# A change to a kernel

A Trainium2 kernel in raw Bass. Each change is traced through the code before it is run; then its result is given, and at the end why.

## The inputs

From the reference program:

~~~python
D_MODEL = 1024
BATCH = 1
SEQ = 512
DEPTH = 1
DEC_BATCH = 8
DEC_SEQ = 1
PAST_LEN = 2048
PAGE_SIZE = 128
D_RNN = 1280
RNN_BLOCKS = 16
RNN_BW = D_RNN // RNN_BLOCKS
CONV_W = 4
LRU_C = 8.0
N_HEADS = 16
N_KV = 4
HEAD_DIM = 64
GROUP = N_HEADS // N_KV
WINDOW = 128
ROPE_THETA = 10000.0
Q_W = N_HEADS * HEAD_DIM
KV_W = N_KV * HEAD_DIM
PEER_HEADS = 8
N_KEYS = 128
N_EXPERTS = N_KEYS * N_KEYS
PEER_DK = 256
PEER_DHALF = PEER_DK // 2
PEER_TOPK = 16
PEER_HK = PEER_HEADS * PEER_TOPK
PEER_CHUNK = 64
EPS = 1e-6
NEG = -1e30
IN_SPLITS = [D_RNN, 2 * D_RNN, 2 * D_RNN + Q_W, 2 * D_RNN + Q_W + KV_W,
             2 * D_RNN + Q_W + 2 * KV_W, 2 * D_RNN + Q_W + 2 * KV_W + D_MODEL]
D_IN = 2 * D_RNN + Q_W + 2 * KV_W + 2 * D_MODEL
kernel_name = "hybrid_rglru_swa_peer_decode_step"
~~~

The reference program's inputs, by name, type and shape:

~~~text
x_prompt: float32 [1, 512, 1024]
x_sample: float32 [8, 1, 1024]
state_conv: float32 [1, 8, 3, 1280]
state_rnn: float32 [1, 8, 1280]
cache_win_k: float32 [1, 8, 128, 4, 64]
cache_win_v: float32 [1, 8, 128, 4, 64]
c_prompt: float32 [1, 1024]
c_sample: float32 [8, 1024]
g_norm1: float32 [1, 1024]
g_norm2: float32 [1, 1024]
g_final: float32 [1024]
w_mod: float32 [1, 1024, 6144]
b_mod: float32 [1, 6144]
w_in: float32 [1, 1024, 6144]
conv_w: float32 [1, 4, 1280]
conv_b: float32 [1, 1280]
w_a: float32 [1, 16, 80, 80]
b_a: float32 [1, 1280]
w_i: float32 [1, 16, 80, 80]
b_i: float32 [1, 1280]
lam: float32 [1, 1280]
w_rnn_out: float32 [1, 1280, 1024]
sinks: float32 [1, 16]
w_attn_out: float32 [1, 1024, 1024]
w_out: float32 [1, 1024, 1024]
w_pq: float32 [1, 1024, 2048]
sub_keys: float32 [1, 8, 2, 128, 128]
u_tab: float32 [1, 16384, 1024]
v_tab: float32 [1, 16384, 1024]
~~~

## The kernel

This version passes the check below. Parts that the changes do not touch are left out, as marked.

~~~python
from contextlib import ExitStack
import concourse.bass as bass
from concourse import mybir
F32 = mybir.dt.float32
F32R = mybir.dt.float32r
U32 = mybir.dt.uint32
BF16 = mybir.dt.bfloat16
ALU = mybir.AluOpType
ACT = mybir.ActivationFunctionType
AX = mybir.AxisListType
P = 128
D = 1024
SEQ = 512
NB = 8
N = SEQ + NB
DC = D // P
# ... lines 17 to 21 left out
NH, NKV, HD = 16, 4, 64
G = NH // NKV
HH = HD // 2
KVW = NKV * HD
TILES = SEQ // P
# ... lines 27 to 29 left out
PH, NKEYS, TOPK = 8, 128, 16
NCOND = 1 + NB
EPS = 1e-6
PAST, THETA = 2048, 10000.0
SLOT = 8
UPLACES = 9
# ... lines 36 to 38 left out
BAND = [list(range((P * j) // RBW * RBW // P, (-(-P * (j + 1) // RBW) * RBW - 1) // P + 1)) for j in range(RC)]
# ... lines 40 to 53 left out
CT = 2
CP = CT * P
W = CP + NB
TOK = (CP, W)
# ... lines 58 to 61 left out
for _name, _w in (("ident", P), ("ones", P), ("mask", 2 * P), ("iota", TOPK), ("gsel", NKV), ("turn", P), ("sel16", P),
# ... lines 63 to 66 left out
PIECE_COLS = {"band": 6 * P, "rnn": RC * P, "keys": 4 * P}
OWN, EXTRA = 5, 6
SLOTW = RC * P
NACC = 5
STEPS = CT * NKV
NO, PIECE_NO, LAST, FIRST = {}, {}, {}, {}
# ... lines 73 to 78 stand in the diff
NMODS = 6 * DC // 4
MODS = {"first": [("mod", 0), ("mod", 1)], "second": [("mod", 2), ("mod", 3)] + [("modT", i) for i in range(4)],
        ("xr", 2): [("mod", 4)], ("xr", 4): [("modT", 4)], ("xr", 6): [("mod", 5)], ("xr", 8): [("modT", 5)],
        ("v", CT - 1): [("mod", 6)], ("band", RC - 1): [("modT", 6), ("mod", 7)], ("turn", QK_THEN[-2]): [("modT", 7)],
        "scores": [("mod", 8)], ("o", 0): [("modT", 8), ("mod", 9)], ("o", 1): [("modT", 9)],
        "norm": [("mod", 10), ("mod", 11)], "rows": [("modT", 10), ("modT", 11)]}
def _plan():
    def product(ch, name, i=0, pieces=(), cost=0.0):
        NO[ch, name, i] = len(NO)
        COST.append(cost)
        for p in pieces:
            key = (ch,) + p
            if key not in PIECE_NO:
                PIECE_NO[key] = len(PIECE_NO)
                FIRST[key] = len(NO) - 1
            LAST[key] = len(NO)
    def mods(ch, place):
        for what, i in MODS.get(place, ()) if ch == 0 else ():
# ... lines 97 to 103 left out
    def chunk(ch):
# ... lines 105 to 119 left out
        for c in QK_THEN:
            block(ch, "qk", c)
            product(ch, "turn", last, (), 0.45)
            mods(ch, ("turn", last))
            last = c
        product(ch, "turn", last, (), 0.45)
        mods(ch, "scores")
        block(ch, "gr", 0)
        product(ch, "s", 0, (), 0.9)
        product(ch, "s", 1, (), 0.9)
        block(ch, "gr", 1)
        for i in range(STEPS):
            for kb in range(0 if ch or i >= NKV else 1, 2):
                product(ch, "t", 2 * i + kb, (), 1.0)
            if i + 1 < STEPS:
                product(ch, "s", 2 * i + 2, (), 0.9)
                product(ch, "s", 2 * i + 3, (), 0.9)
            for c in GR_AT[i]:
# ... lines 138 to 143 stand in the diff
            mods(ch, ("rnn", c))
            if ch and c in SAMPLE_AT:
                product(ch, "sample", SAMPLE_AT[c], (), SAMPLE_COST[SAMPLE_AT[c]])
        block(ch, "gate_a", 0)
# ... lines 148 to 153 left out
        product(ch, "norm", 1, (), 3.5)
        mods(ch, "norm")
        for i in range(2 * (CT + ch)):
            product(ch, "rowsx", i, (), 1.0)
        mods(ch, "rows")
        for pair in range(PH // 2):
            for c in range(4 * pair, 4 * pair + 4):
                block(ch, "pq", c)
                if ch == 0 and c == 1:
                    product(0, "first", 0, (("keys", 0),), 0.5)
            for t in range(CT + ch):
                product(ch, "keys", (CT + ch) * pair + t, (("keys", pair),), 0.9)
            for i in range(0 if pair else 2 * (CT + ch)):
                product(ch, "rowsh", i, (), 1.0)
            if pair == 1:
                if ch:
                    product(ch, "spread", 0, (), 0.9)
# ... lines 171 to 177 stand in the diff
    mods(0, "second")
    for ch in range(2):
        chunk(ch)
_plan()
PIECES = sorted(PIECE_NO, key=PIECE_NO.get)
SPLIT_NO = {p: n for n, p in enumerate(q for q in PIECES if q[0] == 0 and q[1] in ("gate_r", "gate_a", "attn", "out"))}
# ... lines 184 to 186 left out
def _slots():
    slot, nth, after, last, count, place = {}, {}, {}, {}, {}, [0, 0]
    for p in PIECES:
        late = int(FIRST[p] >= PEER_FROM)
        if p == (0, "keys", 0):
            place[1] = place[0] % (OWN + EXTRA) + 1
        s = place[late] % (OWN if late else OWN + EXTRA)
        place[late] += 1
        slot[p], after[p] = s, last.get(s, 0)
        count[s] = count.get(s, 0) + 1
# ... lines 197 to 200 left out
HEADS = TILES * PH
GROUPS = 2 * HEADS
# ... lines 203 to 211 left out
FIRST_GROUP = [next(g for g, (head, _, _) in enumerate(GROUP) if head == h) for h in range(HEADS + 1)]
# ... lines 213 to 218 left out
U_SLOTS = V_SLOTS = SLOT * (GROUPS + 1)
U_QUARTERS = U_SLOTS // 2
QUAD = 4
# ... lines 222 to 224 left out
def _limits(parts):
    limits = []
    share = [4 + len(slots) for slots in V_AT]
    for (lo, hi), quarters in (((PEER_FROM, HALF_WAY), HALF_QUARTER), ((HALF_WAY, NPRODUCTS), LAST_QUARTER - HALF_QUARTER)):
        total, spent, at = sum(COST[lo:hi]), 0.0, lo
# ... lines 230 to 239 left out
def _v_slots():
    quarters, done, k = [], 0, 0
    window = PARTS * 2 * PH * CT
    while done < V_SLOTS:
        early = V_FIRST * max(0, min(k, V_TURN) - V_LAG) + V_SECOND * max(0, min(k, window) - V_TURN)
        before = V_FIRST * (V_TURN - V_LAG) + V_SECOND * (window - V_TURN)
# ... lines 246 to 255 left out
QUARTERS = len(V_AT) + SUMS_LAG + 1
TILE_AT = [next(k for k, slots in enumerate(V_AT) if SLOT * last + SLOT - 1 in slots) + SUMS_LAG for last in LAST_GROUP]
V_FROM = [next(k for k, slots in enumerate(V_AT) if SLOT * g in slots) for g in range(GROUPS + 1)]
NWEIGHTS, NINDEX, NTURN, NNAMES = 26, 3, 3, 4
# ... lines 260 to 267 stand in the diff
U_FILLS = [len(range(j, U_SLOTS, UPLACES)) for j in range(SLOT)]
U_LAST = [range(j, U_SLOTS, UPLACES)[-1] for j in range(SLOT)]
A_H = 0
A_XC = A_H + 2 * CW
# ... lines 272 to 275 left out
A_U = A_RING + OWN * SLOTW
A_V = A_U + UPLACES * D
A_HCUR = A_V + SLOT * D
A_Y = A_HCUR + 2 * D
A_SPREAD = A_Y + 4 * D
A_TURN = A_SPREAD + NTURN * SLOT * 32
# ... lines 282 to 295 left out
def peer_program(nc, X, Wd, O):
    ctx = ExitStack()
    with ctx:
        def sb(name, shape, dt=F32):
            return ctx.enter_context(nc.sbuf_tensor(name, shape, dt))
        def sem(name):
            return ctx.enter_context(nc.semaphore(name))
        def rounded(name, at, n):
            with ExitStack() as place:
                if at:
                    place.enter_context(nc.sbuf_tensor(name + "_before", [P, at], F32))
                return place.enter_context(nc.sbuf_tensor(name, [P, n], F32R))[:, :].rearrange("p (k n) -> p k n", k=DC)
# ... lines 308 to 312 left out
        def packed(name, at, n):
            with ExitStack() as place:
                place.enter_context(nc.sbuf_tensor(name + "_before", [P, at], F32))
                return place.enter_context(nc.sbuf_tensor(name, [P, n], BF16))[:, :]
# ... lines 317 to 320 left out
        mod = sb("mod", [P, 6 * DC, NCOND])
# ... lines 322 to 330 left out
        with ExitStack() as place:
            h_banks = [place.enter_context(nc.psum_tensor(f"h_bank{i}", [P, 2, 512], F32)) for i in range(2)]
# ... lines 333 to 338 left out
        def area(a, n, c=None):
            v = arena[:, a:a + n]
            return v if c is None else v.rearrange("p (c n) -> p c n", c=c)
# ... lines 342 to 347 left out
        ident, ones = cst("ident"), cst("ones")
# ... lines 349 to 385 left out
        pq = [area(A_PQ0, CW, DC), area(A_H, CW, DC)]
        spill = [area(A_SPILL, 512), area(A_SPILL + 512, 512), area(A_GEL, 512)]
        h_later = [area(A_XC, D), area(A_XC + D, D)]
# ... lines 389 to 395 stand in the diff
        ysum, xin, gt2p, gfin = [area(A_Y + i * D, D) for i in range(4)]
        spread = [area(A_SPREAD + i * SLOT * 32, SLOT * 32) for i in range(NTURN)]
        apart = [area(A_TURN + i * 2 * P, 2 * P) for i in range(2)]
# ... lines 399 to 416 left out
        s_c, s_par, s_x, s_const, s_const2, s_conv0 = [sem(n) for n in ("s_c", "s_par", "s_x", "s_const", "s_const2", "s_conv0")]
        s_cs, s_xres, s_kc, s_vc = sem("s_cs"), sem("s_xres"), sem("s_kc"), sem("s_vc")
        s_w = [sem(f"s_w{i}") for i in range(OWN + EXTRA)]
        s_ready = sem("s_ready")
        s_free = [sem(f"s_free{i}") for i in range(NACC)]
        s_d, s_a = sem("s_d"), sem("s_a")
        s_sig0, s_cond = sem("s_sig0"), sem("s_cond")
        s_h = sem("s_h")
        s_sq = sem("s_sq")
        s_hi, s_lo, s_hhi, s_hlo, s_ohi, s_olo = [sem(n) for n in ("s_hi", "s_lo", "s_hhi", "s_hlo", "s_ohi", "s_olo")]
        s_tap, s_cv, s_conv = sem("s_tap"), sem("s_cv"), sem("s_conv")
        s_elam, s_lam = sem("s_elam"), sem("s_lam")
        s_tanh, s_decay, s_var, s_root = sem("s_tanh"), sem("s_decay"), sem("s_var"), sem("s_root")
        s_gates, s_state = sem("s_gates"), sem("s_state")
        s_kz, s_rot, s_keyz = sem("s_kz"), sem("s_rot"), sem("s_keyz")
        s_hg = sem("s_hg")
        s_sm, s_exp, s_prob = sem("s_sm"), sem("s_exp"), sem("s_prob")
        s_sv, s_smax, s_sa, s_o = sem("s_sv"), sem("s_smax"), sem("s_sa"), sem("s_o")
        s_stale = sem("s_stale")
        s_mg, s_x1 = sem("s_mg"), sem("s_x1")
        s_sp = [sem(f"s_sp{i}") for i in range(NSPILL)]
        s_st = sem("s_st")
        s_stage = [sem(f"s_stage{i}") for i in range(2)]
        s_top, s_fv, s_fexp, s_idx, s_gs = sem("s_top"), sem("s_fv"), sem("s_fexp"), sem("s_idx"), sem("s_gs")
        s_keyi, s_keyx, s_nfv, s_names = sem("s_keyi"), sem("s_keyx"), sem("s_nfv"), sem("s_names")
# ... lines 442 to 448 stand in the diff
        s_split, s_named = sem("s_split"), sem("s_named")
        s_mask, s_apart, s_turned, s_vidx, s_spread, s_vidxread = [sem(n) for n in ("s_mask", "s_apart", "s_turned", "s_vidx", "s_spread", "s_vidxread")]
        s_gfin = sem("s_gfin")
        s_xin, s_xins = sem("s_xin"), sem("s_xins")
        s_yfree, s_x2, s_rms, s_fin, s_store = sem("s_yfree"), sem("s_x2"), sem("s_rms"), sem("s_fin"), sem("s_store")
        s_passed = sem("s_passed")
        def await_product(eng, ch, name, i=0):
            n = NO[ch, name, i]
            eng.wait_ge(s_ready, n + 1)
            return acc[n % NACC]
        def release(ins, ch, name, i=0):
            ins.then_inc(s_free[NO[ch, name, i] % NACC], 1)
        def await_read(eng, ch, name, i=0):
            n = NO[ch, name, i]
            eng.wait_ge(s_free[n % NACC], n // NACC + 1)
# ... lines 464 to 476 left out
        for ch in range(2):
# ... lines 478 to 490 left out
        def turns_at(k):
            found = []
            for lead in (NAMES_LEAD, TURN_LEAD):
                at = k + lead - 2
# ... lines 495 to 502 left out
        def _(sp):
# ... lines 504 to 506 left out
            def load(p):
                name, i = p[1], p[2]
                if PIECE_AFTER[p]:
                    sp.wait_ge(s_ready, PIECE_AFTER[p])
# ... lines 511 to 536 left out
            def dense():
# ... lines 538 to 552 left out
                for ch in range(2):
# ... lines 554 to 557 left out
                    else:
# ... lines 559 to 574 left out
                        sp.dma_start(area(A_CACHE, 2048), X["caches"][:, 2048:4096]).then_inc(s_vc, 16)
                    yield from load_while(NO[ch, "gate_a", DC - 1] + 1)
                    yield NO[ch, "gate_a", DC - 1]
                    await_product(sp, ch, "gate_a", DC - 1)
                    n, at = TOK[ch], ch * CP
                    sp.dma_start(x1[:, :, 0:n], X["xT"].rearrange("p (c n) -> p c n", c=DC)[:, :, at:at + n]).then_inc(s_xres, 16)
                    yield from load_while(NO[ch, "out", DC - 1] + 1)
                    if ch == 0:
                        yield NO[ch, "out", DC - 1]
                        await_product(sp, ch, "out", DC - 1)
                        sp.dma_start(xT, X["xT"].rearrange("p (c n) -> p c n", c=DC)[:, :, CP:N]).then_inc(s_x, 16)
                        sp.wait_ge(s_rot, RC)
                        for name in ("cos", "sin"):
                            a, b = CONST_COLS[name][0], LOCAL_COLS[name][0]
                            sp.dma_start(const[:, b:b + W], X["const"][:, a + CP:a + N]).then_inc(s_cs, 16)
# ... lines 590 to 600 left out
                            store_spill(ch, "keys", n, key_rows[tile_of(ch, t), :, cols] if t < CT else key_srows[:, cols],
                                        rows_of(t))
            def load_stage(head):
# ... lines 604 to 613 left out
                else:
# ... lines 615 to 618 left out
                    sp.dma_start(stage[a][0:NB * PH, :], key_srows.rearrange("b (h k) -> (b h) k", h=PH)).then_inc(s_stage[a], 16)
            def load_xin(tile):
                ch, t = divmod(tile, CT) if tile < TILES else (1, CT)
# ... lines 622 to 625 left out
                if tile == TILES:
                    sp.wait_ge(s_ready, NO[1, "pq", 2 * PH - 1] + 1)
# ... lines 628 to 634 left out
                if tile == TILES:
                    sp.dma_start(O["ys"], hcur[1][0:NB, :]).then_inc(s_stores, 16)
                else:
                    sp.dma_start(O["y"][tile + 1], ysum).then_inc(s_store, 16)
# ... lines 639 to 646 stand in the diff
                    load_stage(STAGE_AT.index(k, 1))
                if k == RANK_FROM[SAMPLE_HEAD] + 5:
                    sp.wait_ge(s_idx, SAMPLE_HEAD + 1)
                    for e in range(2):
                        sp.dma_start(eidx_s[e:P:2, :], eidx[SAMPLE_HEAD % NINDEX][0:PH * NB, SLOT * e:SLOT * e + SLOT]).then_inc(s_sidx, 16)
                    load_xin(TILES)
                if k == RANK_FROM[SAMPLE_HEAD] + 7:
# ... lines 654 to 660 stand in the diff
                        if ORDER[o] < TILES - 1:
                            load_xin(ORDER[o] + 1)
                        store_tile(ORDER[o])
            store_tile(TILES - 1)
# ... lines 665 to 668 left out
        def _(pe):
            issued = [0]
            def take(ch, name, i=0):
                n = NO[ch, name, i]
                assert n == issued[0], (ch, name, i)
                issued[0] += 1
                if n >= NACC:
                    pe.wait_ge(s_free[n % NACC], n // NACC)
                return acc[n % NACC]
            def project(ch, name, c, rhs, ks=DC):
                w = await_piece(pe, (ch, name, c))[:, 0:ks * P].rearrange("p (k m) -> p k m", k=ks)
                a, n = take(ch, name, c), TOK[ch]
                for k in range(ks):
# ... lines 682 to 685 left out
                    mm = pe.matmul(a[:, 0:n], w[:, k, :], rhs[:, k, 0:n], start=(k == 0), stop=(k == ks - 1))
                mm.then_inc(s_ready, 1)
            def project_split(name, c, hi, lo):
# ... lines 689 to 692 left out
                for k in range(DC):
# ... lines 694 to 697 left out
                    mm = pe.matmul(a[:, 0:CP], w2[:, k, :], hi[:, k, :], start=False, stop=(k == DC - 1))
                mm.then_inc(s_ready, 1)
            def modulations(ch, place):
                for what, i in MODS.get(place, ()) if ch == 0 else ():
                    yield NO[0, what, i]
                    if what == "mod":
                        ws = [await_piece(pe, (0, "mod", 4 * i + q))[:, 0:D].rearrange("p (k m) -> p k m", k=DC) for q in range(4)]
                        a = take(0, "mod", i)
                        for k in range(DC):
                            for q in range(4):
                                mm = pe.matmul(a[32 * q:32 * q + 32, 0:P], cond[:, k, :], ws[q][:, k, :], start=(k == 0), stop=(k == DC - 1))
                    else:
                        a = take(0, "modT", i)
                        await_read(pe, 0, "mod", i)
                        mm = pe.transpose(a[:, 0:P], mrow[i], ident)
                    mm.then_inc(s_ready, 1)
            def square_sum(ch, which, squares):
                a, n = take(ch, "norm", which), TOK[ch]
                for k in range(DC):
                    mm = pe.matmul(a[:, 0:n], ones, squares[:, k, 0:n], start=(k == 0), stop=(k == DC - 1))
                mm.then_inc(s_ready, 1)
# ... lines 719 to 725 left out
            def bands(ch, b):
                n = TOK[ch]
                for j in range(HALF5 * b, HALF5 * b + HALF5):
                    w = await_piece(pe, (ch, "band", j))[:, 0:6 * P].rearrange("p (g i m) -> p g i m", g=2, i=3)
                    for gate in range(2):
                        yield NO[ch, "band", 2 * j + gate]
                        a = take(ch, "band", 2 * j + gate)
                        for i, k in enumerate(BAND[j]):
                            mm = pe.matmul(a[:, 0:n], w[:, gate, i, :], xc[:, k, 0:n], start=(i == 0), stop=(i == len(BAND[j]) - 1))
# ... lines 735 to 741 left out
            def values(ch, t):
# ... lines 743 to 745 left out
                for k in range(DC):
                    mm = pe.matmul(a[0:rows, 0:KVW], hT[:, k, t * P:t * P + rows], ws[k // 4][:, k % 4, :],
                                   start=(k == 0), stop=(k == DC - 1))
                mm.then_inc(s_ready, 1)
            def att_scores(ch, i):
# ... lines 751 to 757 left out
                for half in range(2):
                    yield NO[ch, "s", 2 * i + half]
                    a = take(ch, "s", 2 * i + half)
                    for e in range(2):
                        j = 2 * half + e
                        mm = pe.matmul(a[:, e * 2 * P + lo:(e + 1) * 2 * P], qk[:, g // 2 * G + j, t * P:(t + 1) * P],
                                       kz[:, g, t * P + lo:(t + 2) * P], start=True, stop=True)
                    mm.then_inc(s_ready, 1)
            def att_transposes(ch, i):
                pe.wait_ge(s_prob, STEPS * ch + i + 1)
                for kb in range(0 if ch or i >= NKV else 1, 2):
                    yield NO[ch, "t", 2 * i + kb]
                    a = take(ch, "t", 2 * i + kb)
                    for j in range(G):
                        mm = pe.transpose(a[:, j * P:(j + 1) * P], probs[i % 2][:, j, kb * P:kb * P + P], ident)
                    mm.then_inc(s_ready, 1)
            def att_values(ch, i):
# ... lines 775 to 777 left out
                for kb in range(first, 2):
                    await_read(pe, ch, "t", 2 * i + kb)
                for kb in range(first, 2):
                    slot = (tile_of(ch, t) - 1 + kb) % 3
                    mm = pe.matmul(a[:, :], v_row[:, slot, g // 2 * P:(g // 2 + 1) * P], probsT[i % 2][:, kb, :],
                                   start=(kb == first), stop=(kb == 1))
                mm.then_inc(s_ready, 1)
            def sample_product(n):
                a = take(1, "sample", n)
                if n == 0:
# ... lines 788 to 793 left out
                    mm = pe.matmul(a[:, P:P + 1], sp_prod, ones[:, 0:1], start=True, stop=True)
                elif n == 1:
                    pe.wait_ge(s_sa, 1)
                    pe.transpose(a[:, 0:P], sp_sT, ident)
                    mm = pe.matmul(a[:, 256:512], cst("sel16")[0:NB, :], v_row[0:NB, 3, :], start=True, stop=True)
                elif n == 2:
                    pe.wait_ge(s_sv, 2)
                    mm = pe.transpose(a[:, 0:P], sp_p[:, 0:P], ident)
                else:
                    pe.wait_ge(s_vc, 16)
                    await_read(pe, 1, "sample", 2)
# ... lines 805 to 809 left out
                    mm = pe.matmul(a[0:HD, 256:256 + P], sp_v, sp_dg, start=True, stop=True)
                mm.then_inc(s_ready, 1)
            def token_rows(ch, name, src):
                for i in range(2 * (CT + ch)):
# ... lines 814 to 817 left out
                    for k in range(4):
                        mm = pe.transpose(a[0:rows, k * P:(k + 1) * P], src[:, 4 * h + k, t * P:t * P + rows], ident)
                    mm.then_inc(s_ready, 1)
            def first_scores():
                wk = await_piece(pe, (0, "keys", 0))[:, 0:4 * P].rearrange("p (c k) -> p c k", c=4)
                yield NO[0, "first", 0]
                a = take(0, "first", 0)
                for c in range(2):
                    await_read(pe, 0, "pq", c)
                    mm = pe.matmul(a[:, c * P:(c + 1) * P], pq[0][:, c, 0:P], wk[:, c, :], start=True, stop=True)
                mm.then_inc(s_ready, 1)
            def key_products(ch, pair):
                q, h = divmod(pair, 2)
                wk = await_piece(pe, (ch, "keys", pair))[:, 0:4 * P].rearrange("p (c k) -> p c k", c=4)
                for c in range(4 * pair, 4 * pair + 4):
                    await_read(pe, ch, "pq", c)
                for t in range(CT + ch):
                    rows = rows_of(t)
                    yield NO[ch, "keys", (CT + ch) * pair + t]
                    a = take(ch, "keys", (CT + ch) * pair + t)
                    for c in range(4):
# ... lines 839 to 844 stand in the diff
                    project(ch, "xr", c, hT)
                    yield from modulations(ch, ("xr", c))
                for t in range(CT + ch):
# ... lines 848 to 854 left out
                for c in QK_FIRST:
                    yield NO[ch, "qk", c]
                    project(ch, "qk", c, hT)
                    if last is not None:
# ... lines 859 to 876 left out
                for i in range(STEPS):
# ... lines 878 to 881 left out
                    for c in GR_AT[i]:
                        yield NO[ch, "gr", c]
                        project(ch, "gr", c, hT)
# ... lines 885 to 890 stand in the diff
                        project(1, "gate_r", c, hT)
                    else:
                        if c == 0:
# ... lines 894 to 935 left out
                if ch == 0:
                    take(0, "norm", 1)
                    sum_early(DC - 1).then_inc(s_ready, 1)
# ... lines 939 to 944 left out
                for pair in range(PH // 2):
# ... lines 946 to 950 left out
                    yield NO[ch, "keys", (CT + ch) * pair]
# ... lines 952 to 954 left out
                    if pair == 1:
                        if ch:
                            for h in range(2):
                                yield NO[1, "spread", h]
                                a = take(1, "spread", h)
                                for e in range(2):
                                    await_read(pe, 1, "rowsh", 2 * CT + e)
                                pe.matmul(a[:, :], cst("sel16")[0:NB, :], srows[0:NB, h * 512:(h + 1) * 512],
                                          start=True, stop=True).then_inc(s_ready, 1)
# ... lines 964 to 981 stand in the diff
                yield NO[0, "norm", 0]
                first_norm(0)
                yield from modulations(0, "second")
                for ch in range(2):
                    yield from chunk(ch)
            def turns(k):
                named, weighted = turns_at(k + 1)
                if named is None and weighted is None:
                    return
                before = [t for t in (turns_at(e) for e in range(k + 1))]
                names = [t[0] for t in before if t[0] is not None]
                weights = [t[1] for t in before if t[1] is not None]
                if not names:
                    pe.wait_ge(s_mask, 1)
                    await_read(pe, 0, "norm", 1)
# ... lines 997 to 1000 left out
                if named is not None:
# ... lines 1002 to 1004 left out
                if weighted is not None:
# ... lines 1006 to 1008 left out
            def expert_sums(g, a):
                o = GROUP[g][2]
                first = a == 0 and (g == 0 or GROUP[g - 1][2] != o)
# ... lines 1012 to 1025 stand in the diff
            course.until(PEER_FROM)
            for k in range(QUARTERS):
                if k < len(LIMITS):
                    course.until(MIDDLE[k])
                if SUMS_LAG <= k < len(V_AT) + SUMS_LAG:
                    for s in V_AT[k - SUMS_LAG]:
                        if s % QUAD == QUAD - 1:
                            expert_sums(s // SLOT, s % SLOT // QUAD)
# ... lines 1034 to 1037 left out
        def _(act):
# ... lines 1039 to 1044 left out
            def take(ch, name, i=0):
                return await_product(act, ch, name, i)
# ... lines 1047 to 1057 left out
            def round_piece(n):
                p = next(q for q in SPLIT_NO if SPLIT_NO[q] == n)
                src = await_piece(act, p)
                if n >= NHI:
                    before = next(q for q in SPLIT_NO if SPLIT_NO[q] == n - NHI)
                    await_product(act, *before)
                act.copy(w_hi[n % NHI], src[:, 0:D].rearrange("p (k n) -> p k n", k=DC)).then_inc(s_hi, 1)
# ... lines 1065 to 1070 left out
            def gate_batch(ch, b):
# ... lines 1072 to 1078 left out
                for j in range(HALF5 * b, HALF5 * b + HALF5):
                    await_read(act, ch, "band", 2 * j)
# ... lines 1081 to 1301 left out
            def number(head):
# ... lines 1303 to 1307 left out
                at = fresh(FIRST_GROUP[head])[0]
                act.copy(eidx[head % NINDEX].rearrange("p (g k) -> p g k", g=2), known[:, at:at + 2, 0, :]).then_inc(s_idx, 1)
            def weights(g):
# ... lines 1311 to 1320 left out
                at, over = fresh(g)
# ... lines 1322 to 1406 left out
        def _(dve):
# ... lines 1408 to 1438 left out
            def scale_rows(ch, which, dst, src, r):
# ... lines 1440 to 1442 left out
                for c in range(DC):
                    ins = dve.tensor_tensor(dst[:, c, 0:n], src[:, c, 0:n], r[:, 0:n], ALU.mult)
                link(ins)
            def gains(shift, g):
                gain = mod[:, shift + DC:shift + 2 * DC, :]
                link(dve.scalar_tensor_tensor(gain, gain, 1.0, g.unsqueeze(2).to_broadcast([P, DC, NCOND]), ALU.add, ALU.mult))
            def modulate(ch, shift, rows, to):
                gain = mod[:, shift + DC:shift + 2 * DC, :]
# ... lines 1451 to 1564 left out
            def sample_queries():
# ... lines 1566 to 1572 left out
                for kk in range(2):
                    ins = dve.tensor_tensor(sp_prod.rearrange("p (b k h) -> p b k h", b=NB, k=2)[:, :, kk, :],
# ... lines 1575 to 1577 left out
            def sample_stage(n):
                a = await_product(dve, 1, "sample", n)
                if n == 1:
                    await_read(dve, 1, "sample", 0)
# ... lines 1582 to 1584 left out
                    await_read(dve, 1, "sample", 1)
# ... lines 1586 to 1594 left out
                    dve.tensor_scalar(sp_dg, ident, sp_p[:, P:P + 1], None, ALU.mult).then_inc(s_sv, 1)
                elif n == 3:
                    link(dve.tensor_copy(sp_o[0:HD, :], a[0:HD, 0:P]))
                    release(dve.tensor_tensor(sp_o[0:HD, :], sp_o[0:HD, :], a[0:HD, 256:256 + P], ALU.add), 1, "sample", 3)
                    await_read(dve, 1, "sample", 3)
# ... lines 1600 to 1603 left out
            def merge_rnn(ch, c):
                n = TOK[ch]
                a = await_product(dve, ch, "rnn", c)
                await_read(dve, ch, "gate_r", c)
                release(dve.scalar_tensor_tensor(mg[:, c, 0:n], gelt[c % 2][:, 0:n], 1.0, a[:, 0:n], ALU.add, ALU.mult), ch, "rnn", c)
                await_read(dve, ch, "rnn", c)
# ... lines 1610 to 1615 left out
            def merge_attn(ch, c):
                n = TOK[ch]
                a = await_product(dve, ch, "attn", c)
                await_read(dve, ch, "gate_a", c)
                tmp = mtmp[c % 2][:, 0:n]
                release(dve.scalar_tensor_tensor(tmp, gelt[c % 2][:, 0:n], 1.0, a[:, 0:n], ALU.add, ALU.mult), ch, "attn", c)
                await_read(dve, ch, "attn", c)
# ... lines 1623 to 1630 left out
            def residual(ch, c):
                a = await_product(dve, ch, "out", c)
                if ch:
                    dve.tensor_tensor(sgt[:, NB * c:NB * c + NB], a[:, CP:W], mod[:, gt1 + c, 1:NCOND], ALU.mult)
                release(dve.scalar_tensor_tensor(x1[:, c, 0:CP], a[:, 0:CP], mod[:, gt1 + c, 0:1], x1[:, c, 0:CP], ALU.mult, ALU.add),
                        ch, "out", c)
                await_read(dve, ch, "out", c)
                if ch:
# ... lines 1639 to 1644 stand in the diff
                    await_product(dve, 0, "keys", CT * PH // 2 - 1)
                    modulate(1, 0, xT, hT)
                for c in range(RC):
                    yield NO[ch, "xr", c]
                    conv(ch, c)
                    yield from modulations(ch, ("xr", c))
                if ch:
# ... lines 1652 to 1694 left out
                for i in range(STEPS):
# ... lines 1696 to 1702 left out
                            gate_rows(ch, c)
                    for c in GR_AT[i]:
                        yield NO[ch, "gr", c]
                        gate_rows(ch, c)
# ... lines 1707 to 1712 stand in the diff
                else:
                    dve.sem_inc(s_o, 1)
                    link(dve.tensor_scalar(mod[:, gt1:gt1 + DC, :], mod[:, gt1:gt1 + DC, :], 0.5, None, ALU.mult))
                if ch == 0:
# ... lines 1717 to 1747 left out
                yield NO[ch, "norm", 1]
                scale_rows(ch, 1, h2T, x1, rstd2)
                modulate(ch, 3 * DC, h2T, h2T)
                yield from modulations(ch, "rows")
# ... lines 1752 to 1762 stand in the diff
                dve.wait_ge(s_c, 16)
                dve.wait_ge(s_sig0, 1)
                dve.tensor_tensor(cond[:, :, 0:NCOND], cond[:, :, 0:NCOND], cT, ALU.mult).then_inc(s_cond, 1)
                dve.wait_ge(s_par, 16)
# ... lines 1767 to 1770 left out
                for i in range(4):
                    await_read(dve, 0, "modT", i)
# ... lines 1773 to 1776 left out
            def dot_products(g, js):
                o = GROUP[g][2]
                if js[0] == 0:
                    if g >= 2:
                        dve.wait_ge(s_wcol, g - 1)
                    if g == 0 or GROUP[g - 1][2] != o:
                        tile = ORDER[o]
                        for h in range(2):
                            if tile == TILES:
                                await_read(dve, 1, "spread", h)
                            else:
                                await_read(dve, tile // CT, "rowsh", 2 * (tile % CT) + h)
                for j in js:
                    nth, place = divmod(SLOT * g + j, UPLACES)
                    row, h = u_row[place], h_of[o]
                    if g >= BANK_FROM:
                        dve.wait_ge(s_bank, o - CT + 1)
                        row, h = row.rearrange("p (h n) -> p h n", h=2), h_banks[BANK_OF[o]][:, :, :]
                    dve.wait_ge(s_u[place], 16 * (nth + 1))
                    dve.tensor_tensor_reduce(row, row, h, 1.0, 0.0, ALU.mult, ALU.add,
                                             dots[g % 2][:, j:j + 1]).then_inc(s_urd, 1)
# ... lines 1798 to 1801 left out
            def best_keys(head):
                a = head % 2
                if head == 0:
                    await_read(dve, 0, "first", 0)
# ... lines 1806 to 1832 left out
            def experts(head):
# ... lines 1834 to 1841 left out
                at, over = fresh(FIRST_GROUP[head])
# ... lines 1843 to 1880 left out
            def add_residual(o):
                tile = ORDER[o]
                rows = P if tile < TILES else NB
                dst, x, gain = (ysum, xin, gt2p) if tile < TILES else (hcur[1], xin_s, gt2s)
# ... lines 1885 to 1896 left out
            def final_norm(o):
# ... lines 1898 to 1902 left out
                if o == 0:
                    dve.wait_ge(s_gfin, 16)
# ... lines 1905 to 1942 left out
        def _(pool):
            def settled():
                pool.sem_inc(s_passed, 1)
            def gather(row, table, idx, signal, more):
                settled()
                pool.indirect_dma_start(out=row, out_offset=None, in_=table,
                                        in_offset=bass.IndirectOffsetOnAxis(ap=idx, axis=0), **more).then_inc(signal, 16)
            def gather_u(g, j):
# ... lines 1951 to 1956 left out
                n = SLOT * g + j
                if n >= UPLACES:
                    pool.wait_ge(s_urd, n - UPLACES + 1)
# ... lines 1960 to 1972 stand in the diff
                n = TURN_NO[g]
                pool.wait_ge(s_vidx, n + 1)
                gather(row, X["v_tab"], vidx[n % NNAMES][:, j:j + 1], signal, {"engine_sem": s_vidxread} if j == SLOT - 1 else {})
# ... lines 1976 to 2001 left out
def kernel(**inputs):
# ... lines 2003 to 2076 left out
    arrays = {
# ... lines 2078 to 2083 left out
        "gfin": np.tile(z["g_final"], (P, 1)), "u_tab": one["u_tab"], "v_tab": one["v_tab"],
# ... lines 2085 to 2088 left out
    sent, X, Wd, O = {}, {}, {}, {}
# ... lines 2090 to 2095 left out
    for name, shape in outs.items():
        O[name] = nc.dram_tensor(f"out_{name}", shape, F32, kind="ExternalOutput").ap()
# ... lines 2098 to 2106 left out
        rows = rows.reshape(NB, P - 1, NKV, HD)
# ... lines 2108 to 2112 left out
~~~

## The check

Each version is built for the chip and then run in the instruction-level simulator with its race detector on. The run must end, and the outputs must be finite and agree with the reference within bounds. A version can fail by a data race, a semaphore race, a deadlock, NaN or inf, wrong values, a read of memory that it has not written, or a refusal by the build. The simulator fills memory that was never written with NaN and refuses most reads of bytes that still belong to an earlier tile.

## Change 1, to the kernel above

~~~diff
--- before.py
+++ after.py
@@ -73,6 +73,7 @@
 COST = []
 QK_FIRST, QK_THEN = (8, 9, 0, 1), (2, 3, 4, 5, 6, 7)
 GR_EARLY = 2
+GT2_AT = 6
 GR_AT = ((2,), (3,), (4,), (5,), (6,), (7,), (8,), (9,))
 SAMPLE_AT = {1: 0, 2: 1, 3: 2, 4: 3}
 SAMPLE_COST = (3.5, 1.0, 0.5, 6.0)
@@ -138,6 +139,8 @@
                 block(ch, "gr", c)
             product(ch, "o", i, (), 1.5)
             mods(ch, ("o", i))
+            for h in range(2 if ch and i == GT2_AT else 0):
+                product(0, "gt2", h, (), 0.9)
         for c in range(DC):
             block(ch, "gate_r", c)
             product(ch, "rnn", c, (("rnn", c),), 4.4)
@@ -171,7 +174,7 @@
                     product(ch, "spread", 1, (), 0.9)
                 else:
                     product(1, "norm", 0, (), 3.5)
-        for i in range(2):
+        for i in range(2 if ch else 0):
             product(ch, "gt2", i, (), 0.9)
     mods(0, "first")
     product(0, "norm", 0, (), 3.5)
@@ -260,8 +263,16 @@
 assert all(g + NWEIGHTS > (V_FROM[g] + 4) // PARTS + 2 for g in range(GROUPS))
 assert all(V_FROM[g] - TURN_LEAD > PARTS * g + WEIGHTS_LAG for g in range(GROUPS))
 IN_U_PLACE = [g for g in range(SAMPLE_GROUP + 1, GROUPS + 1) if V_FROM[g] > U_QUARTERS and (GROUPS - g) % 2 == 0]
-V_BEFORE = [max([e for e in range(g) if (e in IN_U_PLACE) == (g in IN_U_PLACE)], default=None) for g in range(GROUPS + 1)]
-V_NTH = [sum(1 for e in range(g + 1) if (e in IN_U_PLACE) == (g in IN_U_PLACE)) for g in range(GROUPS + 1)]
+V_WIDE, BLOCKS = 12, 3
+def _v_place(quad):
+    g, a = divmod(quad, 2)
+    if g in IN_U_PLACE:
+        return BLOCKS + a
+    return quad % BLOCKS if g < V_WIDE else quad % 2
+V_PLACE = [_v_place(quad) for quad in range(2 * (GROUPS + 1))]
+V_BEFORE = [max([e for e in range(quad) if V_PLACE[e] == place], default=None) for quad, place in enumerate(V_PLACE)]
+V_NTH = [V_PLACE[:quad + 1].count(place) for quad, place in enumerate(V_PLACE)]
+TILE_ROWS_AT = 66
 BANK_FROM = -(-(LAST_QUARTER + 1 - DOTS_LAG) // PARTS)
 BANK_OF = {CT: 1, CT + 1: 0, CT + 2: 1}
 BANK_AT = {CT: LAST_QUARTER, CT + 1: LAST_QUARTER + 1, CT + 2: PARTS * (LAST_GROUP[CT] + 1) + DOTS_LAG + 1}
@@ -389,7 +400,7 @@
         h_samples, gt2s = area(A_XC + 2 * D, D), area(A_XC + 3 * D, D)
         srows, xin_s = area(A_H + CW, D), area(A_H + CW + D, D)
         u_row = [area(A_U + j * D, D) for j in range(UPLACES)]
-        vt_row = [area(A_V + j * D, D) for j in range(SLOT)]
+        vt_row = [area(A_V + j * D, D) for j in range(SLOT)] + [area(A_Y + j * D, D) for j in range(QUAD)]
         hcur = [area(A_HCUR + i * D, D) for i in range(2)]
         h_of = hcur + [h_samples, h_later[1]]
         h_of.insert(CT, h_later[0])
@@ -442,7 +453,7 @@
         s_sw, s_stores = sem("s_sw"), sem("s_stores")
         s_sidx, s_idxread = sem("s_sidx"), sem("s_idxread")
         s_u = [sem(f"s_u{j}") for j in range(UPLACES)]
-        s_vt = [sem(f"s_vt{j}") for j in range(SLOT)]
+        s_vt = [sem(f"s_vt{j}") for j in range(BLOCKS * QUAD)]
         s_urd, s_vrd = sem("s_urd"), sem("s_vrd")
         s_bank = sem("s_bank")
         s_gl, s_wcol = sem("s_gl"), sem("s_wcol")
@@ -639,8 +650,6 @@
             course = Course(dense())
             course.until(PEER_FROM)
             for k in range(QUARTERS + 8):
-                if k == 4:
-                    sp.dma_start(gfin, X["gfin"]).then_inc(s_gfin, 16)
                 if k < len(LIMITS):
                     course.until(LIMITS[k])
                 if k in STAGE_AT[1:]:
@@ -654,7 +663,9 @@
                     sp.wait_ge(s_gs, SAMPLE_HEAD + 1)
                     for e in range(2):
                         sp.dma_start(w_s[e:P:2, :], gs[SAMPLE_HEAD % 3][0:PH * NB, SLOT * e:SLOT * e + SLOT]).then_inc(s_sw, 16)
-                if k == 8:
+                if k == TILE_ROWS_AT:
+                    sp.wait_ge(s_vrd, 2 * V_WIDE)
+                    sp.dma_start(gfin, X["gfin"]).then_inc(s_gfin, 16)
                     load_xin(0)
                 for o in range(TILES):
                     if k == TILE_AT[o] + 5:
@@ -839,6 +850,19 @@
                         mm = pe.matmul(a[0:rows, c * P:(c + 1) * P], pq[q][:, 4 * h + c, t * P:t * P + rows], wk[:, c, :],
                                        start=True, stop=True)
                     mm.then_inc(s_ready, 1)
+            def last_gains(ch):
+                for h in range(2):
+                    yield NO[ch, "gt2", h]
+                    if ch == 0:
+                        await_read(pe, 0, "modT", NMODS - 2 + h)
+                    a = take(ch, "gt2", h)
+                    for k in range(4):
+                        gain = mod[:, 5 * DC + 4 * h + k, :]
+                        if ch:
+                            mm = pe.transpose(a[0:NB, k * P:(k + 1) * P], gain[:, 1:NCOND], ident)
+                        else:
+                            mm = pe.matmul(a[:, k * P:(k + 1) * P], gain[:, 0:1].to_broadcast([P, P]), ident, start=True, stop=True)
+                    mm.then_inc(s_ready, 1)
             def chunk(ch):
                 for c in range(RC):
                     yield NO[ch, "xr", c]
@@ -885,6 +909,8 @@
                     yield NO[ch, "o", i]
                     att_values(ch, i)
                     yield from modulations(ch, ("o", i))
+                    if ch and i == GT2_AT:
+                        yield from last_gains(0)
                 for c in range(DC):
                     yield NO[ch, "gate_r", c]
                     if ch:
@@ -964,18 +990,8 @@
                         else:
                             yield NO[1, "norm", 0]
                             first_norm(1)
-                for h in range(2):
-                    yield NO[ch, "gt2", h]
-                    if ch == 0:
-                        await_read(pe, 0, "modT", NMODS - 2 + h)
-                    a = take(ch, "gt2", h)
-                    for k in range(4):
-                        gain = mod[:, 5 * DC + 4 * h + k, :]
-                        if ch:
-                            mm = pe.transpose(a[0:NB, k * P:(k + 1) * P], gain[:, 1:NCOND], ident)
-                        else:
-                            mm = pe.matmul(a[:, k * P:(k + 1) * P], gain[:, 0:1].to_broadcast([P, P]), ident, start=True, stop=True)
-                    mm.then_inc(s_ready, 1)
+                if ch:
+                    yield from last_gains(1)
             def dense():
                 pe.wait_ge(s_cond, 2)
                 yield from modulations(0, "first")
@@ -1012,14 +1028,17 @@
                 pe.wait_ge(s_spread, g + 1)
                 if first and o:
                     pe.wait_ge(s_yfree, o)
-                rows_v, landed = (u_row, s_u) if g in IN_U_PLACE else (vt_row, s_vt)
-                for j in range(QUAD * a, QUAD * a + QUAD):
-                    pe.wait_ge(landed[j], 16 * (V_NTH[g] + (U_FILLS[j] if g in IN_U_PLACE else 0)))
+                quad = 2 * g + a
+                in_u = V_PLACE[quad] >= BLOCKS
+                at = QUAD * (V_PLACE[quad] - BLOCKS if in_u else V_PLACE[quad])
+                rows_v, landed = (u_row, s_u) if in_u else (vt_row, s_vt)
+                for j in range(at, at + QUAD):
+                    pe.wait_ge(landed[j], 16 * (V_NTH[quad] + (U_FILLS[j] if in_u else 0)))
                 for h in range(2):
                     for q in range(QUAD):
                         j = QUAD * a + q
                         rows = slice(32 * q, 32 * q + 32) if g != SAMPLE_GROUP else slice(0, 32)
-                        mm = pe.matmul(y[rows, h, :], spread[g % NTURN][:, 32 * j:32 * j + 32], rows_v[j][:, h * 512:(h + 1) * 512],
+                        mm = pe.matmul(y[rows, h, :], spread[g % NTURN][:, 32 * j:32 * j + 32], rows_v[at + q][:, h * 512:(h + 1) * 512],
                                        start=first and (g != SAMPLE_GROUP or q == 0), stop=True, skip_group_check=True)
                 mm.then_inc(s_vrd, 1)
             course = Course(dense())
@@ -1639,6 +1658,12 @@
                     dve.tensor_tensor(x1[:, c, CP:W], x1[:, c, CP:W], sgt[:, NB * c:NB * c + NB], ALU.add).then_inc(s_x1, 1)
                 else:
                     dve.sem_inc(s_x1, 1)
+            def last_gains(ch):
+                for h in range(2):
+                    yield NO[ch, "gt2", h]
+                    a, rows = await_product(dve, ch, "gt2", h), NB if ch else P
+                    release(dve.tensor_copy((gt2s if ch else gt2p)[0:rows, h * 512:(h + 1) * 512], a[0:rows, :]), ch, "gt2", h)
+                    await_read(dve, ch, "gt2", h)
             def chunk(ch):
                 n = TOK[ch]
                 if ch:
@@ -1707,6 +1732,9 @@
                     yield NO[ch, "o", i]
                     att_output(ch, i)
                     yield from modulations(ch, ("o", i))
+                    if ch and i == GT2_AT:
+                        dve.wait_ge(s_vrd, 2 * V_WIDE)
+                        yield from last_gains(0)
                 await_read(dve, ch, "o", STEPS - 1)
                 if ch:
                     sample_queries()
@@ -1752,11 +1780,8 @@
                 if ch == 0:
                     yield NO[1, "norm", 0]
                     scale_rows(1, 0, xT, xT, rstd)
-                for h in range(2):
-                    yield NO[ch, "gt2", h]
-                    a, rows = await_product(dve, ch, "gt2", h), NB if ch else P
-                    release(dve.tensor_copy((gt2s if ch else gt2p)[0:rows, h * 512:(h + 1) * 512], a[0:rows, :]), ch, "gt2", h)
-                    await_read(dve, ch, "gt2", h)
+                if ch:
+                    yield from last_gains(1)
             def dense():
                 dve.memset(cond, 0.0).then_inc(s_cond, 1)
                 link(dve.memset(st_conv, 0.0))
@@ -1960,13 +1985,17 @@
                 idx = eidx[head % NINDEX][:, part * SLOT + j:part * SLOT + j + 1] if g != SAMPLE_GROUP else eidx_s[:, j:j + 1]
                 gather(u_row[n % UPLACES], X["u_tab"], idx, s_u[n % UPLACES], {"engine_sem": s_idxread} if part and j == SLOT - 1 else {})
             def gather_v(g, j):
-                row, signal = (u_row[j], s_u[j]) if g in IN_U_PLACE else (vt_row[j], s_vt[j])
-                if g == 0:
+                a, q = divmod(j, QUAD)
+                quad = 2 * g + a
+                in_u = V_PLACE[quad] >= BLOCKS
+                at = QUAD * (V_PLACE[quad] - BLOCKS if in_u else V_PLACE[quad]) + q
+                row, signal = (u_row[at], s_u[at]) if in_u else (vt_row[at], s_vt[at])
+                if V_BEFORE[quad] is not None:
+                    pool.wait_ge(s_vrd, V_BEFORE[quad] + 1)
+                elif in_u:
+                    pool.wait_ge(s_urd, U_LAST[at] + 1)
+                else:
                     pool.wait_ge(s_ready, EXTRA_OVER)
-                elif V_BEFORE[g] is None:
-                    pool.wait_ge(s_urd, U_LAST[j] + 1)
-                else:
-                    pool.wait_ge(s_vrd, 2 * V_BEFORE[g] + j // QUAD + 1)
                 if g == SAMPLE_GROUP:
                     gather(row, X["v_tab"], eidx_s[:, j:j + 1], signal, {})
                     return
~~~

### Trace

1. Hunks in order.
   - Adds `GT2_AT = 6`.
   - `_plan` moves the two products `(0, "gt2", h)` from the end of chunk 0 to just after `o` 6 of chunk 1.
   - `V_PLACE`, `V_BEFORE` and `V_NTH` now go by quad of four rows, and `TILE_ROWS_AT = 66` is new.
   - `vt_row` gains four rows at `A_Y`, which are also `ysum`, `xin`, `gt2p` and `gfin`. `s_vt` grows from 8 to 12 semaphores.
   - SP moves the `gfin` load (k = 4) and `load_xin(0)` (k = 8) to k = 66, behind `s_vrd >= 24`.
   - PE and DVE get `last_gains`. DVE waits `s_vrd >= 24` before chunk 0's one.
   - `expert_sums` and `gather_v` index by quad.

2. Do all engines follow the same product order? The plan emits `product(0, "gt2", h)` after `product(ch, "o", i)` and `mods` when `ch and i == 6`. PE runs `att_values(ch, 6)`, then `modulations`, then `last_gains(0)`. DVE does the same after `att_output`. Each take on PE asserts `n == issued[0]`, and the order is o 6, gt2 0, gt2 1, which matches. Chunk 1's own gt2 stays at its end under `if ch`, as `range(2 if ch else 0)` does. The bank is `acc[n % 5]` with n from `NO`, and both sides compute it from the same table, so this is consistent.

3. Operands of the moved matmuls: `gain[:, 0:1].to_broadcast([P, P])` with `ident`, unchanged, output 4 x 128 = 512 fp32 columns, one PSUM bank. Is `mod[:, 5*DC...]` still intact this late? The printed DVE scaling touches `mod[:, gt1:gt1 + DC]`, and chunk 1's gt2 reads columns 1 to 8 of the same rows later still. The columns were filled by modT 10 and 11, placed at "rows" in chunk 0, and `await_read(pe, 0, "modT", 10 + h)` stays with the move. That read wait therefore precedes the matmul.

4. Place table by hand. Quads 0 to 23 (g < 12) use `quad % 3`: quad 0 -> 0, 1 -> 1, 2 -> 2, 3 -> 0, ..., 21 -> 0, 22 -> 1, 23 -> 2. From quad 24: 24 -> 0, 25 -> 1. `V_BEFORE[3] = 0`, so the gather waits `s_vrd >= 1`. `V_BEFORE[24] = 21` gives wait 22, and `V_BEFORE[25] = 22` gives wait 23. `V_BEFORE[26] = 24` gives wait 25. `expert_sums` increments `s_vrd` once per quad on its last matmul, in quad order, and the Trainium skill's TensorE page states that matmuls complete in program order. Thus `s_vrd >= e + 1` means quad e has been read. Each reuse of a row is covered.

5. Landing counts. `V_NTH[quad]` is the number of uses of the place up to and including this quad. Place 0: quad 0 -> 1, quad 3 -> 2, quad 21 -> 8, quad 24 -> 9. Each of the four semaphores gets 16 per use, and PE waits `16 * V_NTH`. Can a later gather fill the count early? It issues only after `s_vrd` shows the earlier quad was multiplied, hence after PE met the earlier count. One DMA per semaphore is in flight, so no partial counts mix.

6. U places. For g in `IN_U_PLACE`, place is 3 + a, `at = 4 * a + q = j`, giving `u_row[j]` and `s_u[j]`. PE uses `at = QUAD * a` and waits `16 * (V_NTH + U_FILLS[j])`, the same sum as before. The first such quads have `V_BEFORE` None and wait `s_urd >= U_LAST[at] + 1`. Later ones wait for the previous quad of the same half. The matmul reads `rows_v[at + q]` while the spread columns keep `j = 4a + q`, so row and weight match.

7. First quads in `vt_row`: 0, 1 and 2 have no predecessor and take `s_ready >= EXTRA_OVER`. The old code did that for all of group 0, and group 1 waited on group 0. Quad 2 now writes `A_Y` behind EXTRA_OVER alone. What else was in `A_Y`? The old kernel loaded `gfin` at k = 4 and `xin` at k = 8 after `course.until(PEER_FROM)`. Lines 349 to 385, which may show another occupant of `ysum`'s or `gt2p`'s words, are left out. Nothing printed puts one there.

8. Tile rows against V rows. Place 2 is last used by quad 23, read when `s_vrd = 24`. Quad 26 onward never returns to place 2. `gt2p` is written by DVE after `s_vrd >= 24`; `gfin` and `xin` are loaded by SP after the same value. `ysum` is first written by `take_sums` on ACT, behind its own wait for `s_vrd >= 2 * (LAST_GROUP[0] + 1)`, and `add_residual` on DVE updates it after that. V data cannot overwrite them, and they cannot overwrite unread V data.

9. Is DVE program order right, gt2p before `add_residual(0)`? Tile 0's last group is 15. The assert `V_FROM[g] - TURN_LEAD > PARTS * g + WEIGHTS_LAG`, with four quarters of two U slots per group, puts V of group 15 beyond quarter 60 plus both leads, and `TILE_AT` adds `SUMS_LAG` and the length of the group. A rough cost sum from the printed sequence (chunk 0's remaining pq and keys, then xr, band, qk, gr and attention) puts o 6 a little past half of the dense work, near quarter 65. The exact `LIMITS` are left out, but the constant 66 fits both.

10. Can the new waits lock? DVE stops at o 6 until PE has done quad 23, which needs `s_spread >= 12`, weights and dots of group 11. U dots of group 11 are at quarters 44 to 47 plus a lag, and its V in the fifties. If DVE meets its wait near 65, all DVE work for group 11 is already issued. PE may run ahead by five accumulators before a stall, and its own sums for quad 23 must come within that span. With quarters in the fifties they come before gt2 on PE too. The margin looks like several quarters, though `V_AT`, `MIDDLE` and `LIMITS` are not printed.

11. SP at k = 66 waits the same 24. Pieces loaded through `LIMITS[65]` are already issued, and PE needs only pieces up to the quarter of quad 23. SP's wait is met by that point. Tile 0's residual waits for `xin`, and its final norm for `gfin`, later than 66, and `store_tile` at `TILE_AT[o] + 5` is also after 66. No cycle shows.

12. Twelve `s_vt` semaphores add four to the count, against the 256 on the core, of which some are reserved. SBUF does not grow, as the new rows alias `A_Y`.

13. Weighing: the index tables, counts and row reuse close. The riskiest new access is quad 2's gather into `A_Y` together with the later overwrite of the same words; the latter closes with `wait_ge(s_vrd, 2 * V_WIDE)` on DVE and SP, and for `ysum` with ACT's own wait for `s_vrd`, the former with `wait_ge(s_ready, EXTRA_OVER)`. The remaining risk is a lock from the unprinted schedule, or an unprinted occupant of `A_Y`. The forecast is that it passes.

Verdict before the run: it passes the check (chance of passing: 80 in 100).

### Result

The version deadlocked.

~~~text
DeadlockException: Deadlock detected!
simulate(): machine quiescent with 25 timeline(s) still parked — deadlock:
  core 0 I-10582: parked on SemWait { wait: SyncWait { sync_type: semaphore, id: 121, ant_name: Some("s_ready"), wait_mode: sem_ge_imm, wait_value: Some(198), wait_reg: None }, receive_overhead_ns: 7 }
  core 0 I-14824: parked on SemWait { wait: SyncWait { sync_type: semaphore, id: 204, ant_name: Some("s_urd"), wait_mode: sem_ge_imm, wait_value: Some(20), wait_reg: None }, receive_overhead_ns: 8 }
  core 0 I-3081: parked on SemWait { wait: SyncWait { sync_type: semaphore, id: 209, ant_name: Some("s_split"), wait_mode: sem_ge_imm, wait_value: Some(3), wait_reg: None }, receive_overhead_ns: 29 }
[cut]
~~~

## Trying a fix

The message is cut. It shows waits on `s_ready >= 198`, `s_urd >= 20` and `s_split >= 3`, likely DVE, Pool and PE. Counting products, partly through left-out lines, makes 197 the last product of chunk 0, `keys` 7. DVE's `chunk(1)` opens with `await_product(dve, 0, "keys", CT * PH // 2 - 1)` and no `yield`. Chunk 0's gt2 yields used to stop DVE's course just before it. The change's `if ch:` removed them, so DVE runs from `norm` 0 of chunk 1, during pair 1, into that wait. Dots stop below 20, and PE likely lacks the third split, so never reaches `keys` 7. A repair must yield before the wait; its own product number is the natural place. `dve.wait_ge(s_vrd, 2 * V_WIDE)` likewise precedes gt2's yield.

~~~diff
--- before.py
+++ after.py
@@ -1668,4 +1668,5 @@
                 n = TOK[ch]
                 if ch:
+                    yield NO[0, "keys", CT * PH // 2 - 1]
                     await_product(dve, 0, "keys", CT * PH // 2 - 1)
                     modulate(1, 0, xT, hT)
@@ -1734,4 +1735,5 @@
                     yield from modulations(ch, ("o", i))
                     if ch and i == GT2_AT:
+                        yield NO[0, "gt2", 0]
                         dve.wait_ge(s_vrd, 2 * V_WIDE)
                         yield from last_gains(0)
~~~

DVE's course now pauses at product 197, so the dots and splits due first are issued, and `modulate(1, 0, xT, hT)` still precedes `xr` 0. The second yield repeats a number, as PE's `keys` yields likely do already. Left are faults that the lock hid: `s_vrd >= 24` at o 6 or at quarter 66 may come too early, or `A_Y` may have an unprinted occupant. Both look less likely than a pass. Chance of passing: 77 in 100.

The patched version passed the check.

The pass confirms that the pauses let the run end and that, with both pauses in place, the waits for `s_vrd >= 24` and the reuse of `A_Y` raise no fault in the simulator; the patched version was not run on a chip. The patch cures the fault and keeps the whole change. Its second hunk is not shown to be needed. The product count, PE's wait for a third split and the way `Course` stops at a yield rest partly on left-out lines.

## Why change 1 failed

The rule comes from the code: a `yield NO[...]` is where the quarter schedule can pause the dense course, while `await_product` contains no yield and blocks DVE's whole queue. Where that product still depends on work that DVE issues behind the wait, a yield must hold DVE back until the product is due. Before the change the gt2 yields, numbered above keys 7, protected the wait. The semaphore cycle does not depend on the checker, so a chip would hang too (not run).

The trace in hindsight. No step visited the place where the removed DVE loop met the start of chunk 1. Step 2 checked only that the new positions match the plan, and did not list the yields removed with the old block. `_plan` emits `product(1, "norm", 0, (), 3.5)` at pair 1, while the last `keys` product of chunk 0 belongs to pair 3.

Step 10 looked for a lock only at the newly added waits, and step 11 closed with "No cycle shows", which is false, without asking whether an old wait had moved earlier in the schedule. Step 13 left the risk of a lock to the unprinted schedule, although the removed yields and the wait behind them are printed. The "near quarter 65" of steps 9 and 10 rests on no printed value of `LIMITS`. The four quarters per group behind quarters 44 to 47 and 60 agree with `SLOT = 8` and `U_QUARTERS = U_SLOTS // 2`, though `PARTS` itself is not printed. Step 9's "Tile 0's last group is 15" was also not derived: `ORDER` and `LAST_GROUP` are not printed. The patched version's pass does not check these estimates one by one. The place and count arithmetic in steps 4 and 5 holds for groups outside `IN_U_PLACE`.

To carry over. When a block is moved within or out of a generator that a schedule pauses at its yields, list the yields that leave with it. Then check that each blocking wait after the gap still follows a yield numbered at least as late as the product it awaits, or that the product needs nothing issued behind that wait.
